# A change to a kernel

A Trainium2 kernel in raw Bass for eight cores. Each change is traced through the code before it is run; then its result is given, and at the end why.

## The inputs

From the reference program:

~~~python
D_MODEL = 1024
BATCH = 8
SEQ = 2048
DEPTH = 2
DEC_BATCH = 128
DEC_SEQ = 1
PAST_LEN = 16384
PAGE_SIZE = 128
N_MIXERS = 2
N_LAYERS_A = (DEPTH + 1) // 2
N_LAYERS_B = DEPTH // 2
D_FF = 2816
CONV_A_WIDTH = 31
CONV_B_WIDTH = 3
RMS_EPS = 1e-6
LN_EPS = 1e-5
FFN_RES_WEIGHT = 0.5
kernel_name = "hybrid_conformer_shortconv_decoder_step"
def setup_inputs(seed: int = 0) -> dict:
    key = jax.random.key(seed)
    ks = iter(jax.random.split(key, 32))
    f32 = jnp.float32
    D = D_MODEL
    def nrm(shape, scale):
        return jax.random.normal(next(ks), shape, f32) * scale
    def gain(shape):
        return 1.0 + 0.02 * jax.random.normal(next(ks), shape, f32)
    return {
        "x_prompt": nrm((BATCH, SEQ, D), 1.0),
        "x_sample": nrm((DEC_BATCH, DEC_SEQ, D), 1.0),
        "state_conv_a": nrm((N_LAYERS_A, DEC_BATCH, CONV_A_WIDTH - 1, D), 1.0),
        "state_conv_b": nrm((N_LAYERS_B, DEC_BATCH, CONV_B_WIDTH - 1, D), 1.0),
        "ffn1_norm": gain((DEPTH, D)),
        "ffn1_w_gate": nrm((DEPTH, D, D_FF), D ** -0.5),
        "ffn1_w_up": nrm((DEPTH, D, D_FF), D ** -0.5),
        "ffn1_w_down": nrm((DEPTH, D_FF, D), D_FF ** -0.5),
        "mix_norm": gain((DEPTH, D)),
        "ffn2_norm": gain((DEPTH, D)),
        "ffn2_w_gate": nrm((DEPTH, D, D_FF), D ** -0.5),
        "ffn2_w_up": nrm((DEPTH, D, D_FF), D ** -0.5),
        "ffn2_w_down": nrm((DEPTH, D_FF, D), D_FF ** -0.5),
        "final_norm": gain((D,)),
        "a_w_pw1": nrm((N_LAYERS_A, D, 2 * D), D ** -0.5),
        "a_b_pw1": nrm((N_LAYERS_A, 2 * D), 0.02),
        "a_w_dw": nrm((N_LAYERS_A, CONV_A_WIDTH, D), CONV_A_WIDTH ** -0.5),
        "a_b_dw": nrm((N_LAYERS_A, D), 0.02),
        "a_ln_g": gain((N_LAYERS_A, D)),
        "a_ln_b": nrm((N_LAYERS_A, D), 0.02),
        "a_w_pw2": nrm((N_LAYERS_A, D, D), D ** -0.5),
        "a_b_pw2": nrm((N_LAYERS_A, D), 0.02),
        "b_w_in": nrm((N_LAYERS_B, D, 3 * D), D ** -0.5),
        "b_w_conv": nrm((N_LAYERS_B, CONV_B_WIDTH, D), CONV_B_WIDTH ** -0.5),
        "b_w_out": nrm((N_LAYERS_B, D, D), D ** -0.5),
    }
~~~

## The kernel

This version passes the check below. Parts that the changes do not touch are left out, as marked.

~~~python
import collections
import contextlib
import numpy as np
import concourse.bass as bass
import concourse.mybir as mybir
from concourse.bass_utils import run_bass_kernel_spmd
F32 = mybir.dt.float32
BF16 = mybir.dt.bfloat16
U8 = mybir.dt.uint8
I16 = mybir.dt.int16
U32 = mybir.dt.uint32
AF = mybir.ActivationFunctionType
# ... lines 13 to 17 left out
SEQ = 2048
NSAMP = 16
TT = SEQ + NSAMP
KC = 8
# ... lines 22 to 24 left out
NT = len(TILES)
# ... lines 26 to 45 left out
C_BDW8 = 416
# ... lines 47 to 49 left out
PH = 8
PW = SEQ // PH
PAIRS = 4
# ... lines 53 to 55 left out
TAPW = 8 * NTAP * 32
# ... lines 57 to 60 left out
DG_SLOTS = 4
NSLOT = 6
SLOT_ELEMS = 2048
HB_W = 2080
O_X = 0
O_XN = O_X + KC * TT * 4
O_HB = O_XN + KC * TT * 2
O_WR = O_HB + KC * HB_W * 2
O_CONST = O_WR + NSLOT * SLOT_ELEMS * 2
O_SEL = O_CONST + NCONST * 4
O_ONES = O_SEL + 64
O_ST = O_ONES + 256
O_RS = O_ST + 4096
O_SQ = O_RS + 4096
O_S = O_SQ + 8192
O_CB = O_S
O_DG = O_CB + 16384
# ... lines 78 to 98 left out
NORM_AFTER_UPDATE = {2: 1, 3: 2, 6: 3, 9: 4, 10: 5, 13: 6}
NORM_GAIN = [C_FFN1N[0], C_MIXN[0], C_FFN2N[0], C_FFN1N[1], C_MIXN[1], C_FFN2N[1], C_FINN]
# ... lines 101 to 109 stand in the diff
        self.name = name
        self.step = step
# ... lines 112 to 117 left out
    def up(self, *key):
        self.total += self.step
        self.clock[self.by] = self.clock.get(self.by, 0) + self.step
        assert self.value.setdefault(key, self.total) == self.total, (self.name, key)
        self.place[key] = self.clock[self.by]
        return self.handle, self.step
    def at(self, *key):
        return self, self.value.get(key, self.step), self.place.get(key, self.step)
# ... lines 126 to 128 left out
    def new(self, *marks):
        out = []
        for mark in marks:
            if mark is None:
                continue
            sig, value, place = mark
            if self.covered.get(sig.by, 0) < place:
                self.covered[sig.by] = place
                out.append((sig.handle, value))
        return out
    def must(self, mark):
        sig, value, place = mark
        self.covered[sig.by] = max(self.covered.get(sig.by, 0), place)
        return sig.handle, value
# ... lines 143 to 151 left out
    for cp in range(4):
# ... lines 153 to 156 left out
    for half in range(2):
# ... lines 158 to 160 left out
    for cp in range(4):
        for kind in "chb":
# ... lines 163 to 167 left out
class Order:
# ... lines 169 to 187 left out
    def queue_norm(self, n, ti, rest=0):
# ... lines 189 to 222 left out
        bank = self.stat()
# ... lines 224 to 258 left out
        for i, (j, ti) in enumerate(order):
# ... lines 260 to 276 left out
        for ti in range(NT):
# ... lines 278 to 289 left out
    def ffn(self, f, hold=3):
        rate = 4 if f == 1 else 2
        for gi, (j0, n) in enumerate(FFN_GROUPS):
# ... lines 293 to 309 left out
            else:
                yield from self.tiled_final_stage("down", FFN_FIRST_UPDATE[f] + gi, (f, gi))
                for mp in range(4):
# ... lines 313 to 340 stand in the diff
        yield "state_in", 0
        yield "state_in", 1
        for i in range(DG_SLOTS):
            yield "taps", i
        for cp in range(4):
            for it, (cc, ti) in enumerate(FIRST_ORDER if cp == 0 else NORMAL_ORDER):
                c = cp * 2 + cc
                yield from self.need(ti)
                yield "pw1", c, ti, self.bank(), self.bank(), self.st()
                yield from self.pump(3, hold=cp == 0 and it < 3)
# ... lines 351 to 358 stand in the diff
        yield ("nap",)
# ... lines 360 to 366 stand in the diff
            yield "conv", i, b
            if DG_SLOTS <= i + 3 < NITEM:
                yield "taps", i + 3
# ... lines 370 to 425 stand in the diff
                self.nbanks = 6
                for half in range(2):
                    yield "refill", ("zs", half), ("z_relay", PAIRS - 1, half)
            for m in range(KC):
# ... lines 430 to 438 stand in the diff
                    yield from tail_step((ti - 1) * KC + m)
                yield from self.pump(1)
# ... lines 441 to 452 left out
        for ti in range(NT):
# ... lines 454 to 457 left out
        for cp in range(KC // 2):
# ... lines 459 to 493 left out
SLOT, FOLLOWS = ring_slots()
# ... lines 495 to 500 left out
def emit(nc, signals):
    def din(name, shape):
        return nc.dram_tensor(name, list(shape), F32, kind="ExternalInput").ap()
    def dout(name, shape):
        return nc.dram_tensor(name, list(shape), F32, kind="ExternalOutput").ap()
# ... lines 506 to 521 left out
    nap = dout("nap", [D, 30])
    nas = dout("nas", [D, NSAMP * 30])
# ... lines 524 to 529 stand in the diff
    w_down = [w_f1d[0], w_f2d[0], w_f1d[1], w_f2d[1]]
    xsrc = xT.rearrange("(c p) t -> p c t", p=128)
# ... lines 532 to 534 left out
    psum = es.enter_context(nc.psum_tensor("ps", [128, 8, 512], F32))
    def view(off, shape, dt):
        isz = 4 if dt in (F32, U32) else 2
        n = int(np.prod(shape))
        v = arena[:, off:off + n * isz].bitcast(dt)
        if len(shape) == 2:
            return v.rearrange("p (a b) -> p a b", a=shape[0])
        if len(shape) == 3:
            return v.rearrange("p (a b c) -> p a b c", a=shape[0], b=shape[1])
        return v
    X = view(O_X, [KC, TT], F32)
    XN = view(O_XN, [KC, TT], BF16)
    HB = view(O_HB, [KC, HB_W], BF16)
    WR = view(O_WR, [NSLOT, SLOT_ELEMS], BF16)
    CONST = view(O_CONST, [NCONST], F32)
    ONES = view(O_ONES, [128], BF16)
    ST = view(O_ST, [2, 512], F32)
# ... lines 552 to 561 left out
    DG = view(O_DG, [DG_SLOTS, TAPW], BF16)
# ... lines 563 to 580 left out
    SBI = view(O_SB + 2112, [KC, NSAMP * 2], F32)
    TAS = view(O_SB + 3136, [NSAMP], F32)
# ... lines 583 to 592 stand in the diff
        return CONST[:, c0:c0 + n]
    clock = {}
    def signal(by, name, step=1):
        sig = signals.setdefault(name, Signal(by, name, step))
        sig.bind(es.enter_context(nc.semaphore(name)), clock)
        return sig
    def landing(name):
        return signal(name, name, 16)
# ... lines 601 to 606 stand in the diff
    sa_in = [landing("sa_in%d" % s) for s in range(2)]
# ... lines 608 to 613 stand in the diff
    stored = landing("stored")
    in_summed = signal("pe", "in_summed")
# ... lines 616 to 619 left out
    pw1ed = signal("pe", "pw1ed")
    convolved = signal("pe", "convolved")
# ... lines 622 to 626 left out
    behind = {"products": produced, "down": downed, "pw1": pw1ed, "pw2": pw2ed, "in_proj": projected, "bout": bouted}
# ... lines 628 to 630 left out
    rooted = signal("act", "rooted")
    silued = signal("act", "silued")
# ... lines 633 to 638 stand in the diff
    last_u = signal("act", "last_u")
    tap2_done = signal("act", "tap2_done")
# ... lines 641 to 660 left out
    sample_squared = signal("pool", "sample_squared")
# ... lines 662 to 686 left out
        for upd, after in NORM_AFTER_UPDATE.items():
# ... lines 688 to 691 left out
        t0, w = TILES[ti]
# ... lines 693 to 699 left out
    def root_of(n, ti, bank):
        w = TILES[ti][1]
        return RS[:, 1, 0:w] if split_norm(n, ti) else psum[:, bank, 0:w]
    def norm_ring(n):
        return {0: SQ0, 2: SQA}.get(n, SQF)
    def norm_acc(n, ti):
        if n == 0 and ti == 3:
            return ACCB3
        if n == 2 and ti % 2 == 0:
# ... lines 709 to 725 stand in the diff
        return cpair(i).rearrange("p a (h t) -> p (a h) t", h=2)
    def zs_part(half):
        return WR[:, SLOT["zs", half], :].rearrange("p (c t) -> p c t", c=KC)
    def last_phases(ti):
        t0 = TILES[ti][0]
        return [q for q in range(PH) if t0 <= (q + 1) * PW - 4 < t0 + prompt_part(ti)]
    def v_end(c, ti):
        return v_made.at(c, ti, "samples" if ti == NT - 1 else last_phases(ti)[-1])
# ... lines 734 to 736 left out
        return TILES[ti][1] if ti < NT - 1 else LASTP
    def tensor(e):
# ... lines 739 to 744 stand in the diff
                for x in early[:-1]:
                    e.wait_ge(*x)
                mm = e.matmul(psum[:, b, 0:w], lhs, rhs, start=(k == 0), stop=(k == len(terms) - 1))
                for x in early[-1:]:
                    mm._wait_ge(*x)
            if done is not None:
                mm.then_inc(*done)
        def xn_terms(unit, half, n, ti, first):
# ... lines 753 to 756 left out
        def unit_mark(unit, half=1):
# ... lines 758 to 762 left out
        for what, *a in Order().whole():
# ... lines 764 to 796 left out
            elif what == "down":
# ... lines 798 to 802 left out
                first = [freed.get(b), gated.at(f, j0 + n - 1, ti), unit_mark(ud)]
# ... lines 804 to 814 left out
            elif what == "pw1":
# ... lines 816 to 818 left out
                group(ba, w, xn_terms(ua, c % 2, 1, ti, [unit_mark(ua), freed.get(ba)]), None)
                group(bg, w, xn_terms(ug, c % 2, 1, ti, [unit_mark(ug), freed.get(bg)]), pw1ed.up(c, ti))
                freed[bg] = sigmoided.at(c, ti)
                freed[ba] = v_end(c, ti)
            elif what == "conv":
# ... lines 824 to 830 stand in the diff
                    for j in range(n):
                        for g in range(4):
                            mm = e.matmul(psum[32 * g:32 * g + 32, b, h * PW:(h + 1) * PW], DGW[:, sl * 8 + h * 4 + g, j, :],
                                          V8[:, (2 * cp + h) * 8 + half * 4 + g, VPAD - j:VPAD - j + PW],
                                          start=(j == 0), stop=(j == n - 1), tile_position=(0, 32 * g))
                            if h == 0 and j == 0 and g == 0:
# ... lines 837 to 843 stand in the diff
                s1b, s2b = ln_banks(q)
                early = new(*((freed.get(s1b), freed.get(s2b)) if c == 0 else ()), sel_set.at(0), ln_squared.at(i))
                for x in early:
                    e.wait_ge(*x)
                for bk, mv, c_first in ((s1b, CBB, 1), (s2b, CQ, 0)):
                    if bk == s1b and c % 2 == 0:
                        continue
                    cols = half_cols(mv[:, i % 4, :])
                    for h in range(2):
                        for g in range(4):
                            mm = e.matmul(psum[32 * g:32 * g + 32, bk, 0:PW], SEL, cols[:, h, :], start=(c == c_first and h == 0),
                                          stop=(c == KC - 1 and h == 1), tile_position=(0, 32 * g))
                mm.then_inc(*ln_summed.up(i))
                if c == KC - 1:
                    freed[s1b] = z_centred.at(i - 1)
                    freed[s2b] = z_scaled.at(i - 1)
# ... lines 860 to 866 stand in the diff
                ti, m, b = a
# ... lines 868 to 876 stand in the diff
                freed[b] = updated.at(PW2_UPDATE, m, ti)
            elif what == "in_proj":
                kind, c, ti, b = a
                unit = ("bin", kind, c // 2)
                group(b, TILES[ti][1], xn_terms(unit, c % 2, 4, ti, [unit_mark(unit), freed.get(b)]), projected.up(kind, c, ti))
                if kind == "c":
                    freed[b] = c_copied.at(c, ti)
                elif kind == "h":
# ... lines 885 to 887 left out
            elif what == "bout":
                m, ti, b = a
                t0, w = TILES[ti]
                unit = ("bout", m // 2)
                wv = slot_view(unit)
                first = [freed.get(b), y_made.at(KC - 1, ti, "tile" if ti < NT - 1 else "samples"), unit_mark(unit)]
# ... lines 894 to 896 left out
    def scalar(e):
        waits = Waits()
        new, must = waits.new, waits.must
# ... lines 900 to 907 left out
        for what, *a in Order().whole():
# ... lines 909 to 918 left out
            elif what == "square":
# ... lines 920 to 936 left out
                if m >= 3 and on_pool(n, ti, m - 3):
                    c = m - 3
                    e.activation(out=X[:, c, t0:t0 + w], in_=X[:, c, t0:t0 + w], func=AF.Copy, scale=ccol(NORM_GAIN[n] + c))._wait_ge(
                        *must(squared.at(n, ti, c))).then_inc(*gained.up(c))
            elif what == "norm_root":
# ... lines 942 to 945 left out
                e.activation(out=RS[:, 0, 0:w], in_=psum[:, bank, 0:w], func=AF.Ln, scale=1.0 / D, bias=ccol(C_EPS_RMS))._wait_ge(
# ... lines 947 to 949 left out
                e.activation(out=root_of(n, ti, bank), in_=RS[:, 0, 0:w], func=AF.Exp, scale=-0.5)._wait_ge(
# ... lines 951 to 959 left out
            elif what == "gate":
# ... lines 961 to 964 left out
                e.activation(out=ST[:, s, 0:w], in_=psum[:, bg, 0:w], func=AF.Silu)._wait_ge(
                    *must(produced.at(f, j, ti))).then_inc(*silued.up(f, j, ti))
                st_freed[s] = gated.at(f, j, ti)
            elif what == "pw1":
# ... lines 969 to 972 left out
                e.activation(out=ST[:, s, 0:w], in_=psum[:, bg, 0:w], func=AF.Sigmoid, bias=ccol(C_BPW1 + 8 + c), scale=1.0)._wait_ge(
                    *must(pw1ed.at(c, ti))).then_inc(*sigmoided.up(c, ti))
                st_freed[s] = v_end(c, ti)
            elif what == "sample_conv":
                (c,) = a
                sl = c % 2
                e.activation(out=SO[:, :, 0:29], in_=SA[:, sl, :, 1:30], func=AF.Copy)._wait_ge(
                    *must(sample_conved.at(c, 1))).then_inc(*state_shifted.up(c, 0))
                e.activation(out=SO[:, :, 29], in_=VS[:, c, :], func=AF.Copy)._wait_ge(
                    *must(v_made.at(c, NT - 1, "samples"))).then_inc(*state_shifted.up(c, 1))
            elif what == "conv_start":
                for x in new(st_freed[0], st_freed[1], squares_read):
# ... lines 985 to 998 stand in the diff
                    e.wait_ge(*x)
                e.activation(out=MV[:, 0, 0:w], in_=psum[:, s1b, 0:w], func=AF.Square, scale=1.0 / D)._wait_ge(
                    *must(sample_summed.at(a[0][1]) if key == "samples" else ln_summed.at(key * KC + KC - 1))).then_inc(*mean_squared.up(key))
                sample_mean_read = variance.at(key)
            elif what in ("ln_root", "sample_root"):
                key, w, s2b = (a[0], PW, ln_banks(a[0])[1]) if what == "ln_root" else ("samples", NSAMP, a[0][1])
                for x in new(roots_free):
                    e.wait_ge(*x)
                e.activation(out=RS[:, 0, 0:w], in_=MV[:, 1, 0:w], func=AF.Ln, scale=1.0, bias=ccol(C_EPS_LN))._wait_ge(
                    *must(variance.at(key))).then_inc(*logged.up("ln", key))
                e.activation(out=psum[:, s2b, 0:w], in_=RS[:, 0, 0:w], func=AF.Exp, scale=-0.5)._wait_ge(
                    *must(logged.at("ln", key))).then_inc(*rooted.up("ln", key))
                roots_free = rooted.at("ln", key)
            elif what == "z_silu":
                (i0,) = a
# ... lines 1014 to 1020 stand in the diff
                        e.activation(out=zs_part(half)[:, c, :], in_=half_cols(cslot(i))[:, h, :], func=AF.Silu,
                                     bias=ccol(C_LNB8 + c * 2 + half), scale=ccol(C_LNG8 + c * 2 + half))._wait_ge(
                            *must(z_scaled.at(i0))).then_inc(*ln_silued.up(i, h))
            elif what == "sample_norm":
                e.activation(out=XN[:, :, SEQ:SEQ + NSAMP], in_=CSB, func=AF.Silu)._wait_ge(
                    *must(sample_normed.at(3))).then_inc(*ln_silued.up("samples"))
            elif what == "a_end":
                st_freed = [ln_silued.at(20, 1), ln_silued.at(21, 1)]
                after_a = sample_mean_read
            elif what == "u":
# ... lines 1031 to 1034 left out
                e.activation(out=ST[:, s, 0:w], in_=psum[:, bc, 0:w], func=AF.Copy)._wait_ge(
                    *must(projected.at("c", c, ti))).then_inc(*c_copied.up(c, ti))
                st_freed[s] = u_made.at(c, ti, "tile" if ti < NT - 1 else "samples")
            elif what == "u_states":
# ... lines 1039 to 1041 left out
                e.activation(out=UBL[:, c, :], in_=UR[:, c % 2, PW * (PH - 1) - 1:SEQ:PW], func=AF.Copy)._wait_ge(
                    *must(u_made.at(c, NT - 1, "tile"))).then_inc(*last_u.up(c, 0))
                e.activation(out=SBO4[:, c, :, 0], in_=SBI4[:, c, :, 1], func=AF.Copy)
                e.activation(out=SBO4[:, c, :, 1], in_=US[:, c, :], func=AF.Copy)._wait_ge(
                    *must(u_made.at(c, NT - 1, "samples"))).then_inc(*last_u.up(c, 1))
            elif what == "short_conv":
# ... lines 1048 to 1055 left out
                e.activation(out=t_of(c), in_=UR[:, c % 2, :], func=AF.Copy, scale=WCB[:, c, 2:3])._wait_ge(
# ... lines 1057 to 1059 left out
                e.activation(out=TAS, in_=US[:, c, :], func=AF.Copy, scale=WCB[:, c, 2:3])._wait_ge(
                    *must(u_made.at(c, NT - 1, "samples"))).then_inc(*tap2_done.up(c, 1))
    def vector(e):
        waits = Waits()
        new, must = waits.new, waits.must
        squares_read = None
        mean_read = None
        e.memset(ONES, 1.0).then_inc(*ones_set.up(0))
        for what, *a in Order().whole():
# ... lines 1069 to 1081 left out
            elif what == "gate":
# ... lines 1083 to 1085 left out
                e.tensor_tensor(out=HB[:, jj, t0:t0 + w], in0=ST[:, s, 0:w], in1=psum[:, bu, 0:w], op=ALU.mult)._wait_ge(
                    *must(silued.at(f, j, ti))).then_inc(*gated.up(f, j, ti))
            elif what == "down":
# ... lines 1089 to 1093 left out
                e.scalar_tensor_tensor(out=X[:, m, t0:t0 + w], in0=psum[:, b, 0:w], scalar=0.5, in1=X[:, m, t0:t0 + w],
                                       op0=ALU.mult, op1=ALU.add)._wait_ge(
# ... lines 1096 to 1101 left out
            elif what == "pw1":
# ... lines 1103 to 1107 left out
                e.scalar_tensor_tensor(out=VST[:, c % 4, t0:t0 + wp], in0=psum[:, ba, 0:wp], scalar=ccol(C_BPW1 + c),
                                       in1=ST[:, s, 0:wp], op0=ALU.add, op1=ALU.mult)._wait_ge(
                    *must(sigmoided.at(c, ti))).then_inc(*v_made.up(c, ti, "tile"))
                for q in last_phases(ti):
                    o = (q + 1) * PW - 4 - t0
                    e.scalar_tensor_tensor(out=VLAST[:, c, :, q], in0=psum[:, ba, o:o + 4], scalar=ccol(C_BPW1 + c),
                                           in1=ST[:, s, o:o + 4], op0=ALU.add, op1=ALU.mult).then_inc(*v_made.up(c, ti, q))
                if ti == NT - 1:
                    e.scalar_tensor_tensor(out=VS[:, c, :], in0=psum[:, ba, wp:wp + NSAMP], scalar=ccol(C_BPW1 + c),
                                           in1=ST[:, s, wp:wp + NSAMP], op0=ALU.add, op1=ALU.mult).then_inc(*v_made.up(c, ti, "samples"))
            elif what == "sample_conv":
                (c,) = a
                sl = c % 2
                for x in new(sa_in[sl].at(c), nas_out.at(c - 1) if c else None):
                    e.wait_ge(*x)
                e.tensor_tensor(out=SO[:, :, :], in0=SA[:, sl], in1=WDW[:, c, 0:30].unsqueeze(1).broadcast_to([128, NSAMP, 30]),
                                op=ALU.mult).then_inc(*sample_conved.up(c, 0))
                e.tensor_reduce(out=TA_S, in_=SO[:, :, :], axis=AX.X, op=ALU.add)._wait_ge(
                    *must(sample_conved.at(c, 0))).then_inc(*sample_conved.up(c, 1))
                e.scalar_tensor_tensor(out=TB_S, in0=VS[:, c, :], scalar=WDW[:, c, 30:31], in1=TA_S, op0=ALU.mult, op1=ALU.add)._wait_ge(
                    *must(sample_conved.at(c, 1))).then_inc(*sample_conved.up(c, 2))
                e.tensor_scalar(out=CSB[:, c, :], in0=TB_S, scalar1=ccol(C_BDW + c), scalar2=None, op0=ALU.add)._wait_ge(
                    *must(sample_conved.at(c, 2))).then_inc(*sample_conved.up(c, 3))
# ... lines 1131 to 1136 stand in the diff
                                       op0=ALU.mult, op1=ALU.subtract)._wait_ge(*must(mean_squared.at(key))).then_inc(*variance.up(key))
            elif what == "z_mean":
                (i,) = a
                s1b = ln_banks(CONV_ITEMS[i][0])[0]
                e.scalar_tensor_tensor(out=pair_quarters(i), in0=psum[:, s1b:s1b + 1, 0:PW].broadcast_to([128, 4, PW]), scalar=-1.0 / D,
                                       in1=pair_quarters(i), op0=ALU.mult, op1=ALU.add).then_inc(*z_centred.up(i))
            elif what == "z_root":
# ... lines 1144 to 1150 left out
            elif what == "sample_norm":
                (banks,) = a
                bc = [128, KC, NSAMP]
                e.scalar_tensor_tensor(out=CSB, in0=psum[:, banks[0]:banks[0] + 1, 0:NSAMP].broadcast_to(bc), scalar=-1.0 / D, in1=CSB,
                                       op0=ALU.mult, op1=ALU.add)._wait_ge(*must(rooted.at("ln", "samples"))).then_inc(*sample_normed.up(0))
                e.tensor_tensor(out=CSB, in0=CSB, in1=psum[:, banks[1]:banks[1] + 1, 0:NSAMP].broadcast_to(bc), op=ALU.mult)._wait_ge(
# ... lines 1157 to 1159 left out
                e.tensor_tensor(out=CSB, in0=CSB, in1=CONST[:, C_LNB:C_LNB + KC].unsqueeze(2).broadcast_to(bc), op=ALU.add)._wait_ge(
                    *must(sample_normed.at(2))).then_inc(*sample_normed.up(3))
            elif what == "pw2_update":
# ... lines 1163 to 1166 left out
                e.scalar_tensor_tensor(out=X[:, m, t0:t0 + w], in0=psum[:, b, 0:w], scalar=ccol(C_BPW2 + m), in1=X[:, m, t0:t0 + w],
                                       op0=ALU.add, op1=ALU.add)._wait_ge(*must(pw2ed.at(ti, m))).then_inc(*updated.up(PW2_UPDATE, m, ti))
            elif what == "u":
# ... lines 1170 to 1175 left out
                e.tensor_tensor(out=UR[:, ub, t0:t0 + wp], in0=ST[:, s, 0:wp], in1=psum[:, bh, 0:wp], op=ALU.mult)._wait_ge(
                    *must(projected.at("h", c, ti))).then_inc(*u_made.up(c, ti, "tile"))
                if ti == NT - 1:
                    for x in new(sb_in.at(0)):
                        e.wait_ge(*x)
                    e.tensor_tensor(out=US[:, c, :], in0=ST[:, s, wp:wp + NSAMP], in1=psum[:, bh, wp:wp + NSAMP],
                                    op=ALU.mult).then_inc(*u_made.up(c, ti, "samples"))
            elif what == "short_conv":
# ... lines 1184 to 1188 left out
                e.scalar_tensor_tensor(out=TR[:, PW:SEQ], in0=u[:, 0:SEQ - PW], scalar=WCB[:, c, 1:2], in1=TR[:, PW:SEQ],
                                       op0=ALU.mult, op1=ALU.add)._wait_ge(*must(tap2_done.at(c, 0)))
                e.scalar_tensor_tensor(out=TR[:, 1:PW], in0=u[:, (PH - 1) * PW:PH * PW - 1], scalar=WCB[:, c, 1:2], in1=TR[:, 1:PW],
                                       op0=ALU.mult, op1=ALU.add).then_inc(*short_conved.up(c, "tap1"))
                e.scalar_tensor_tensor(out=TR4[:, 0:2, 1:PW], in0=u4[:, PH - 2:PH, 0:PW - 1], scalar=WCB[:, c, 0:1], in1=TR4[:, 0:2, 1:PW],
                                       op0=ALU.mult, op1=ALU.add)._wait_ge(*must(short_conved.at(c, "tap1")))
                e.scalar_tensor_tensor(out=TR[:, 2 * PW:SEQ], in0=u[:, 0:SEQ - 2 * PW], scalar=WCB[:, c, 0:1], in1=TR[:, 2 * PW:SEQ],
                                       op0=ALU.mult, op1=ALU.add).then_inc(*short_conved.up(c))
                e.scalar_tensor_tensor(out=TBS, in0=SBI4[:, c, :, 1], scalar=WCB[:, c, 1:2], in1=TAS, op0=ALU.mult, op1=ALU.add)._wait_ge(
                    *must(tap2_done.at(c, 1))).then_inc(*sample_short.up(c, 0))
                e.scalar_tensor_tensor(out=TSS[:, c, :], in0=SBI4[:, c, :, 0], scalar=WCB[:, c, 0:1], in1=TBS, op0=ALU.mult,
                                       op1=ALU.add)._wait_ge(*must(sample_short.at(c, 0))).then_inc(*sample_short.up(c, 1))
# ... lines 1201 to 1213 left out
            elif what == "bout":
# ... lines 1215 to 1218 left out
                e.tensor_tensor(out=X[:, m, t0:t0 + w], in0=psum[:, b, 0:w], in1=X[:, m, t0:t0 + w], op=ALU.add)._wait_ge(
                    *must(bouted.at(m, ti))).then_inc(*updated.up(BOUT_UPDATE, m, ti))
    def gpsimd(e):
        waits = Waits()
        new = waits.new
# ... lines 1224 to 1226 left out
        ln_read = [None] * 4
        def load_unit(u):
            if u[0] == "zs":
                return
            e.dma_start(out=slot_view(u), in_=unit_source(u)).then_inc(*unit_in[SLOT[u]].up(u))
        for x in new(x_in[0, 0].at(0)):
            e.wait_ge(*x)
        for half in range(2):
# ... lines 1235 to 1240 left out
        for ti in range(2, NT):
# ... lines 1242 to 1244 left out
        for what, *a in Order().whole():
            if what == "square":
# ... lines 1247 to 1256 left out
                last = m == (KC - 3 if split_norm(n, ti) else KC - 1)
# ... lines 1258 to 1265 left out
                e.tensor_tensor(out=out[:, 0:w], in0=other[:, 0:w], in1=mine[:, 0:w], op=ALU.add).then_inc(*added.up(n, ti, m))
# ... lines 1267 to 1277 left out
                n, ti, bank = a
                acc_read[norm_acc(n, ti) is not ACCB] = norm_summed.at(n, ti)
# ... lines 1280 to 1288 stand in the diff
                            in_=wtaps[4 * k:4 * k + 4].rearrange("i p m -> (i p) m")).then_inc(*taps_cast[k].up(0))
# ... lines 1290 to 1296 stand in the diff
                e.tensor_tensor(out=CQ[:, r, :], in0=cslot(i), in1=cslot(i), op=ALU.mult).then_inc(*ln_squared.up(i))
                ln_read[r] = ln_summed.at(i)
            elif what == "sample_squares":
# ... lines 1300 to 1302 left out
                e.tensor_tensor(out=CQ_S, in0=CSB, in1=CSB, op=ALU.mult).then_inc(*sample_squared.up(0))
    def sync(e):
        waits = Waits()
        new = waits.new
        load_x(e, 0)
        e.dma_start(out=CONST, in_=consts).then_inc(*consts_in.up(0))
        for what, *a in Order().whole():
# ... lines 1310 to 1312 left out
            elif what == "pw1":
                c, ti, ba, bg, s = a
                rows = slice(c * 128, (c + 1) * 128)
                if c == KC - 1 and ti == NT - 2:
                    for x in new(v_made.at(c, ti, "tile")):
                        e.wait_ge(*x)
                    e.dma_start(out=vb[rows, 0:HEAD], in_=VST[:, c % 4, 0:HEAD]).then_inc(*relay_head.up(0))
                if ti == NT - 1:
                    t0 = HEAD if c == KC - 1 else 0
# ... lines 1322 to 1331 stand in the diff
                q, half = a
# ... lines 1333 to 1343 stand in the diff
                    e.wait_ge(*x)
                e.dma_start(out=nas[c * 128:(c + 1) * 128, :], in_=SO.rearrange("p s k -> p (s k)")).then_inc(*nas_out.up(c))
# ... lines 1346 to 1350 left out
            elif what == "relay_in":
                (c,) = a
                vbc = vb[c * 128:(c + 1) * 128, :].rearrange("(g r) (q t) -> q r g t", g=8, q=PH)
                for q in range(PH):
                    for x in new(relay_head.at(0) if c == KC - 1 and q * PW < HEAD else relay_out[c].at(0)):
                        e.wait_ge(*x)
                    e.dma_start(out=V8[16 * q:16 * q + 16, c * 8:c * 8 + 8, VPAD:VW], in_=vbc[q]).then_inc(*relay_in[c].up(q))
# ... lines 1358 to 1418 left out
def _pack_taps(inp):
# ... lines 1420 to 1423 left out
    for i, (pair, _) in enumerate(CONV_ITEMS):
        cp, half = conv_part(i)
# ... lines 1426 to 1439 left out
def _run(inp, trace=False):
# ... lines 1441 to 1445 left out
    taps = _pack_taps(inp)
# ... lines 1447 to 1457 left out
    for b in range(NCORES):
        sl = slice(b * NSAMP, (b + 1) * NSAMP)
# ... lines 1460 to 1471 left out
def kernel(**inputs):
# ... lines 1473 to 1480 left out
    for b, r in enumerate(res.results):
        sl = slice(b * NSAMP, (b + 1) * NSAMP)
# ... lines 1483 to 1490 left out
~~~

## The check

Each version is built for the chip and then run in the instruction-level simulator with its race detector on. The run must end, and the outputs must be finite and agree with the reference within bounds. A version can fail by a data race, a semaphore race, a deadlock, NaN or inf, wrong values, a read of memory that it has not written, or a refusal by the build. The simulator fills memory that was never written with NaN and refuses most reads of bytes that still belong to an earlier tile. The race detector takes semaphore waits and drains, with what follows from them, as order. Queue order serves between TensorE's matmuls and transposes, except in the row-tile case below; on another engine it does not order a compute instruction's write after an earlier compute instruction's read, whatever the distance. It also counts as data races, when nothing orders them, two engines on one PSUM bank and 32-partition quadrant, reads included; two matmuls from different row tiles of one tiling mode into one bank and quadrant; and two Pool instructions in which different Q7 cores both read or both write the same 16 partitions, the cores being counted from each operand's start partition. A wait on an engine's compute instruction covers its earlier compute instructions. Most reads of SBUF or PSUM bytes last written under another tensor's name are refused, padding included.

## Change 1, to the kernel above

~~~diff
--- before.py
+++ after.py
@@ -101,9 +101,13 @@
 FINAL = 6
 CONV_ITEMS = [(q, k) for q in range(PAIRS) for k in range(KC)]
 NITEM = len(CONV_ITEMS)
+FIRST_PARTS = [(0, 0), (0, 1), (1, 0), (1, 1), (2, 0), (3, 0), (2, 1), (3, 1)]
+RING = 14
+LAG = 3
+EARLY_TAPS = 8
 def conv_part(i):
     q, k = CONV_ITEMS[i]
-    return (k // 2, k % 2) if q == 0 else (k % 4, k // 4)
+    return FIRST_PARTS[k] if q == 0 else (k % 4, k // 4)
 class Signal:
     def __init__(self, by, name, step=1):
         self.by = by
@@ -313,28 +317,25 @@
                     yield "refill", (f, "down", j0, mp), ("down", f, gi, KC - 1, NT - 1)
     def ln_vector(self, q, c):
         i0 = q * KC
-        if c == 2:
+        if c == 3:
+            yield "ln_root", q
             yield "z_mean", i0
-        elif c == 3:
+        elif c == 4:
             yield "z_mean", i0 + 2
             yield "z_root", i0
-        elif c == 4:
+        elif c == 5:
             yield "z_root", i0 + 2
-        elif c in (5, 7):
-            yield "z_mean", i0 + (4 if c == 5 else 6)
         elif c in (6, 8):
-            yield "z_root", i0 + (4 if c == 6 else 6)
+            yield "z_mean", i0 + (4 if c == 6 else 6)
+        elif c in (7, 9):
+            yield "z_root", i0 + (4 if c == 7 else 6)
     def ln_scalar(self, q, c):
-        if c == 2:
-            yield "ln_root", q
-        elif c in (3, 4, 6, 8):
-            yield "z_silu", q * KC + {3: 0, 4: 2, 6: 4, 8: 6}[c]
+        if c in (4, 5, 7, 9):
+            yield "z_silu", q * KC + {4: 0, 5: 2, 7: 4, 9: 6}[c]
     def z_relay(self, q, c):
-        if c == 6 and q > 0:
+        if c == (8 if q == 0 else 6):
             yield "z_relay", q, 0
-        elif c == 9:
-            if q == 0:
-                yield "z_relay", q, 0
+        elif c == 10:
             yield "z_relay", q, 1
     def mixer_a(self):
         yield ("a_start",)
@@ -351,8 +352,8 @@
                 if ti == NT - 1:
                     if c == KC - 1:
                         yield "relay_in", c
-                    yield "sample_conv", c
                     if c < KC - 1:
+                        yield "sample_conv", c
                         yield "relay_in", c
             yield "refill", ("pw1", "a", cp), ("pw1", c, NT - 1)
             yield "refill", ("pw1", "g", cp), ("pw1", c, NT - 1)
@@ -360,7 +361,7 @@
         self.nbanks = 4
         self.next_bank = 0
         yield ("conv_start",)
-        pw2_at = {20: 0, 21: 1, 22: 2, 23: 3, 25: 4, 27: 5, 29: 6, 31: 7}
+        pw2_at = {22: 0, 23: 1, 24: 2, 25: 3, 27: 4, 28: 5, 30: 6, 31: 7}
         update = None
         for i, (q, c) in enumerate(CONV_ITEMS):
             b = self.bank()
@@ -370,56 +371,53 @@
             if update is not None:
                 yield update
                 update = None
-            lq, lc = (q - 1, c) if c >= 2 else (q - 2, c + KC)
+            lq, lc = (q - 1, c) if c >= LAG else (q - 2, c + KC)
             if lq >= 0:
                 yield from self.ln_vector(lq, lc)
-            if i == 1:
+            if i == 4:
                 yield ("sample_squares",)
-            elif i == 5:
+            elif i == 8:
                 sb = self.bank(), self.bank()
                 yield "sample_sum", sb
                 yield "sample_mean_square", sb
                 yield "sample_var", sb
                 yield "sample_root", sb
-            elif i == 6:
+            elif i == 9:
                 yield "sample_norm", sb
             yield "evict", i, b
             yield "ln_square", i
+            if i == 2:
+                yield "sample_conv", KC - 1
             if lq >= 0:
                 yield from self.ln_scalar(lq, lc)
                 yield from self.z_relay(lq, lc)
-            if i >= 2:
-                yield "ln_sum", i - 2
-            if c == 1 and q > 0:
+            if i >= LAG:
+                yield "ln_sum", i - LAG
+            if c == LAG - 1 and q > 0:
                 yield "ln_mean_square", q - 1
                 yield "ln_var", q - 1
             if i in pw2_at:
                 b2 = self.bank()
                 yield "pw2", 0, pw2_at[i], b2
                 update = "pw2_update", 0, pw2_at[i], b2
-        tail_ln = {3: 2, 4: 3, 6: 4, 7: 5, 8: 6, 9: 7, 10: 8}
         def tail_step(k):
-            if k == 0:
-                yield from self.ln_vector(PAIRS - 2, 8)
-                yield from self.ln_scalar(PAIRS - 2, 8)
-                yield "z_relay", PAIRS - 2, 1
-                yield "ln_sum", NITEM - 2
-            elif k == 1:
+            if k < 2:
+                yield from self.ln_vector(PAIRS - 2, 8 + k)
+                yield from self.ln_scalar(PAIRS - 2, 8 + k)
+                if k == 1:
+                    yield "z_relay", PAIRS - 2, 1
+                yield "ln_sum", NITEM - LAG + k
+            elif k == 2:
                 yield "ln_sum", NITEM - 1
                 yield "ln_mean_square", PAIRS - 1
                 yield "ln_var", PAIRS - 1
-                yield from self.ln_scalar(PAIRS - 1, 2)
-            elif k in tail_ln:
-                yield from self.ln_vector(PAIRS - 1, tail_ln[k])
-                if k > 3:
-                    yield from self.ln_scalar(PAIRS - 1, tail_ln[k])
-                if k == 6:
-                    yield "z_relay", PAIRS - 1, 0
-                elif k == 10:
-                    yield "z_relay", PAIRS - 1, 1
+            elif k < 10:
+                yield from self.ln_vector(PAIRS - 1, k)
+                yield from self.ln_scalar(PAIRS - 1, k)
+                if k in (5, 9):
+                    yield "z_relay", PAIRS - 1, k // 9
         yield update
         sums = {(2, 3): 0, (3, 2): 1, (4, 1): 2, (4, 7): 3}
-        tail_squares = {3: (0, 1), 4: (2, 3), 5: (4,), 6: (5, 6), 7: (7,)}
         nxt = NORM_AFTER_UPDATE[PW2_UPDATE]
         for ti in range(1, NT):
             if ti == 3:
@@ -430,9 +428,14 @@
                 b = self.bank()
                 yield "pw2", ti, m, b
                 yield "pw2_update", ti, m, b
-                todo = [(ti, m)]
                 if ti == 1:
-                    todo = [(0, c) for c in range(KC)] if m == 0 else [(1, c) for c in tail_squares.get(m, ())]
+                    todo = [(0, 2 * (m - 4)), (0, 2 * (m - 4) + 1)] if m >= 4 else []
+                elif ti == 2:
+                    todo = [(1, m)]
+                elif ti == 3:
+                    todo = [(2 + (2 * m + i) // KC, (2 * m + i) % KC) for i in range(2)] if m < KC - 1 else [(3, 6), (3, 7)]
+                else:
+                    todo = [(ti, m)]
                 for tt, c in todo:
                     yield "square", nxt, tt, c
                 if ti < 3:
@@ -524,6 +527,7 @@
     nbp = dout("nbp", [D, 2])
     nbs = dout("nbs", [D, NSAMP * 2])
     vb = nc.dram_tensor("vb", [D, SEQ], BF16, kind="Internal").ap()
+    zb = nc.dram_tensor("zb", [PAIRS * 2, 128, KC * PW], BF16, kind="Internal").ap()
     tb = nc.dram_tensor("tb", [NITEM, 128, TAPW], BF16, kind="Internal").ap()
     w_gate = [w_f1g[0], w_f2g[0], w_f1g[1], w_f2g[1]]
     w_up = [w_f1u[0], w_f2u[0], w_f1u[1], w_f2u[1]]
@@ -583,10 +587,10 @@
     TBS = view(O_SB + 3200, [NSAMP], F32)
     SBI4 = SBI.rearrange("p c (s k) -> p c s k", k=2)
     SBO4 = SBO.rearrange("p c (s k) -> p c s k", k=2)
-    C4 = view(O_SQ, [2, 512], F32)
     CBB = XN[:, 0:4, 1536:2048]
     CQ = XN[:, 4:8, 1536:2048]
-    MV = view(O_SQ + 4096, [2, 512], F32)
+    MV = view(O_SQ + 6144, [2, PW], F32)
+    C4 = view(O_RS + 2048, [4, 512], F32)
     WDW = CONST[:, C_WDW:C_WDW + KC * CA_W].rearrange("p (c k) -> p c k", c=KC)
     WCB = CONST[:, C_WCB:C_WCB + KC * CB_W].rearrange("p (c k) -> p c k", c=KC)
     def ccol(c0, n=1):
@@ -601,6 +605,7 @@
     consts_in = landing("consts_in")
     taps_cast = [landing("taps_cast%d" % k) for k in range(8)]
     taps_in = [landing("taps_in%d" % s) for s in range(DG_SLOTS)]
+    taps_first = [landing("taps_first%d" % s) for s in range(DG_SLOTS)]
     x_in = {(ti, j): landing("x_in%d_%d" % (ti, j)) for ti in range(NT) for j in range(X_PIECES[ti])}
     half_in = [landing("half_in%d" % v) for v in range(2)]
     unit_in = [landing("unit_in%d" % s) for s in range(NSLOT)]
@@ -608,6 +613,7 @@
     sb_in = landing("sb_in")
     relay_out = [landing("relay_out%d" % c) for c in range(KC)]
     relay_head = landing("relay_head")
+    z_out = [[landing("z_out%d_%d" % (q, half)) for half in range(2)] for q in range(PAIRS)]
     z_in = [[landing("z_in%d_%d" % (q, half)) for half in range(2)] for q in range(PAIRS)]
     relay_in = [landing("relay_in%d" % c) for c in range(KC)]
     nas_out = landing("nas_out")
@@ -633,6 +639,7 @@
     sigmoided = signal("act", "sigmoided")
     state_shifted = signal("act", "state_shifted")
     evicted = signal("act", "evicted")
+    evicted_too = signal("dve", "evicted_too")
     mean_squared = signal("act", "mean_squared")
     ln_silued = signal("act", "ln_silued")
     c_copied = signal("act", "c_copied")
@@ -709,17 +716,27 @@
             return ACCB0
         return ACCB
     def cslot(i):
-        s_ = i % 12
+        s_ = i % RING
         if s_ < 8:
             return CB[:, s_, :]
         return ST[:, s_ - 8, :] if s_ < 10 else C4[:, s_ - 10, :]
     def cpair(i):
-        s_ = i % 12
+        s_ = i % RING
         if s_ < 8:
             return CB[:, s_:s_ + 2, :]
-        return ST if s_ == 8 else C4
+        return ST if s_ == 8 else C4[:, s_ - 10:s_ - 8, :]
     def ln_banks(q):
         return (6, 7) if q % 2 == 0 else (4, 5)
+    def on_vector(i):
+        return i % 4 == 3
+    def evicted_all(i):
+        return [evicted_too.at(i, 1) if on_vector(i) else evicted.at(i, 1)]
+    def evict_bias(i, h):
+        cp, half = conv_part(i)
+        return ccol(C_BDW8 + (2 * cp + h) * 2 + half)
+    def slot_free(i):
+        return [relay_head.at(0) if i == 6 else None, relay_out[4 + i // 2].at(0) if i < 8 else None,
+                ln_silued.at(i - RING, 1) if i >= RING else None]
     def half_cols(cols):
         return cols.rearrange("p (h t) -> p h t", h=2)
     def pair_quarters(i):
@@ -739,6 +756,7 @@
         waits = Waits()
         new = waits.new
         freed = {}
+        freed_too = {}
         def group(b, w, terms, done):
             for k, (lhs, rhs, marks) in enumerate(terms):
                 early = new(*marks)
@@ -824,7 +842,7 @@
                 i, b = a
                 cp, half = conv_part(i)
                 sl, n = i % DG_SLOTS, JTAPS[CONV_ITEMS[i][0]]
-                early = new(freed.get(b), taps_in[sl].at(i), relay_in[2 * cp].at(PH - 1), relay_in[2 * cp + 1].at(PH - 1))
+                early = new(freed.get(b), freed_too.get(b), (taps_first if i < EARLY_TAPS else taps_in)[sl].at(i), relay_in[2 * cp].at(PH - 1), relay_in[2 * cp + 1].at(PH - 1))
                 for x in early[:-1]:
                     e.wait_ge(*x)
                 for h in range(2):
@@ -837,7 +855,7 @@
                                 for x in early[-1:]:
                                     mm._wait_ge(*x)
                 mm.then_inc(*convolved.up(i))
-                freed[b] = evicted.at(i, 1)
+                freed[b], freed_too[b] = evicted_all(i)[0], None
             elif what == "ln_sum":
                 (i,) = a
                 q, c = CONV_ITEMS[i]
@@ -860,7 +878,7 @@
             elif what == "sample_sum":
                 (banks,) = a
                 for bk, mv in zip(banks, (CBB_S, CQ_S)):
-                    group(bk, NSAMP, [(ONES, mv[:, c, :], [sample_squared.at(0), freed.get(bk)] if c == 0 else []) for c in range(KC)],
+                    group(bk, NSAMP, [(ONES, mv[:, c, :], [sample_squared.at(0), freed.get(bk), freed_too.get(bk)] if c == 0 else []) for c in range(KC)],
                           sample_summed.up(bk))
                     freed[bk] = sample_normed.at(1)
             elif what == "pw2":
@@ -868,9 +886,9 @@
                 t0, w = TILES[ti]
                 unit = ("pw2", m // 2)
                 wv = slot_view(unit)
-                first = [freed.get(b)]
+                first = [freed.get(b), freed_too.get(b)]
                 for q in PW2_NEEDS[ti]:
-                    first += [ln_silued.at("samples")] if q == PAIRS else [z_in[q][0].at(7), z_in[q][1].at(7)]
+                    first += [ln_silued.at("samples")] if q == PAIRS else [z_in[q][0].at(1), z_in[q][1].at(1)]
                 first += [unit_mark(unit)]
                 group(b, w, [(wv[:, k, m % 2 * 128:m % 2 * 128 + 128], XN[:, k, t0:t0 + w], first if k == 0 else [])
                              for k in range(KC)], pw2ed.up(ti, m))
@@ -985,14 +1003,12 @@
                     e.wait_ge(*x)
             elif what == "evict":
                 i, b = a
-                for x in new(relay_head.at(0) if i == 6 else None, relay_out[4 + i // 2].at(0) if i < 8 else None,
-                             ln_silued.at(i - 12, 1) if i >= 12 else None):
-                    e.wait_ge(*x)
-                cp, half = conv_part(i)
-                for h in range(2):
-                    e.activation(out=half_cols(cslot(i))[:, h, :], in_=psum[:, b, h * PW:(h + 1) * PW], func=AF.Identity,
-                                 bias=ccol(C_BDW8 + (2 * cp + h) * 2 + half), scale=1.0)._wait_ge(
-                        *must(convolved.at(i))).then_inc(*evicted.up(i, h))
+                if not on_vector(i):
+                    for x in new(*slot_free(i)):
+                        e.wait_ge(*x)
+                    for h in range(2):
+                        e.activation(out=half_cols(cslot(i))[:, h, :], in_=psum[:, b, h * PW:(h + 1) * PW], func=AF.Identity,
+                                     bias=evict_bias(i, h), scale=1.0)._wait_ge(*must(convolved.at(i))).then_inc(*evicted.up(i, h))
             elif what in ("ln_mean_square", "sample_mean_square"):
                 key, w, s1b = (a[0], PW, ln_banks(a[0])[0]) if what == "ln_mean_square" else ("samples", NSAMP, a[0][0])
                 for x in new(sample_mean_read):
@@ -1014,7 +1030,7 @@
                 for i in (i0, i0 + 1):
                     q = CONV_ITEMS[i][0]
                     cp, half = conv_part(i)
-                    for x in new(z_in[q - 1][half].at(7) if q else pw1ed.at(KC - 1, NT - 1)):
+                    for x in new(z_out[q - 1][half].at(0) if q else pw1ed.at(KC - 1, NT - 1)):
                         e.wait_ge(*x)
                     for h in range(2):
                         c = 2 * cp + h
@@ -1131,6 +1147,14 @@
             elif what == "conv_start":
                 for x in new(squares_read):
                     e.wait_ge(*x)
+            elif what == "evict":
+                i, b = a
+                if on_vector(i):
+                    for x in new(*slot_free(i)):
+                        e.wait_ge(*x)
+                    for h in range(2):
+                        e.tensor_scalar(out=half_cols(cslot(i))[:, h, :], in0=psum[:, b, h * PW:(h + 1) * PW], scalar1=evict_bias(i, h),
+                                        scalar2=None, op0=ALU.add)._wait_ge(*must(convolved.at(i))).then_inc(*evicted_too.up(i, h))
             elif what in ("ln_var", "sample_var"):
                 key, w, s2b = (a[0], PW, ln_banks(a[0])[1]) if what == "ln_var" else ("samples", NSAMP, a[0][1])
                 e.scalar_tensor_tensor(out=MV[:, 1, 0:w], in0=psum[:, s2b, 0:w], scalar=1.0 / D, in1=MV[:, 0, 0:w],
@@ -1280,9 +1304,15 @@
             elif what == "refill":
                 unit, last = a
                 if unit in FOLLOWS:
-                    for x in new(z_in[last[1]][last[2]].at(7) if unit[0] == "zs" else behind[last[0]].at(*last[1:])):
+                    for x in new(z_out[last[1]][last[2]].at(0) if unit[0] == "zs" else behind[last[0]].at(*last[1:])):
                         e.wait_ge(*x)
                     load_unit(FOLLOWS[unit])
+            elif what == "taps" and a[0] < EARLY_TAPS:
+                (i,) = a
+                sl = i % DG_SLOTS
+                for x in new(taps_cast[i // 4].at(0), convolved.at(i - DG_SLOTS) if i >= DG_SLOTS else None):
+                    e.wait_ge(*x)
+                e.dma_start(out=DG[:, sl, :], in_=tb[i]).then_inc(*taps_first[sl].up(i))
             elif what == "cast_taps":
                 (k,) = a
                 e.dma_start(out=tb[4 * k:4 * k + 4].rearrange("i p m -> (i p) m"),
@@ -1290,7 +1320,7 @@
             elif what == "ln_square":
                 (i,) = a
                 r = i % 4
-                for x in new(evicted.at(i, 1), ln_read[r]):
+                for x in new(*evicted_all(i), ln_read[r]):
                     e.wait_ge(*x)
                 if i % 2 == 1:
                     e.tensor_tensor(out=CBB[:, r, :], in0=cslot(i - 1), in1=cslot(i), op=ALU.add)
@@ -1322,10 +1352,10 @@
                     for x in new(v_made.at(c, ti, "tile"), v_zeroed.at(0)):
                         e.wait_ge(*x)
                     e.dma_start(out=vb[rows, t0:], in_=VST[:, c % 4, t0:]).then_inc(*relay_out[c].up(0))
-            elif what == "taps":
+            elif what == "taps" and a[0] >= EARLY_TAPS:
                 (i,) = a
                 sl = i % DG_SLOTS
-                for x in new(taps_cast[i // 4].at(0), convolved.at(i - DG_SLOTS) if i >= DG_SLOTS else None):
+                for x in new(taps_cast[i // 4].at(0), convolved.at(i - DG_SLOTS)):
                     e.wait_ge(*x)
                 e.dma_start(out=DG[:, sl, :], in_=tb[i]).then_inc(*taps_in[sl].up(i))
             elif what == "z_relay":
@@ -1333,11 +1363,14 @@
                 last = [i for i in range(NITEM) if CONV_ITEMS[i][0] == q and conv_part(i)[1] == half][-1]
                 for x in new(ln_silued.at(last, 1)):
                     e.wait_ge(*x)
-                for g in range(4):
-                    for ph in range(2):
-                        p0, t0 = 32 * g + 16 * ph, (2 * q + ph) * PW
-                        e.dma_start(out=XN[half * 64 + g * 16:half * 64 + g * 16 + 16, :, t0:t0 + PW],
-                                    in_=zs_part(half)[p0:p0 + 16]).then_inc(*z_in[q][half].up(2 * g + ph))
+                e.dma_start(out=zb[2 * q + half], in_=WR[:, SLOT["zs", half], :]).then_inc(*z_out[q][half].up(0))
+                by_channel = zb[2 * q + half].rearrange("(g ph r) n -> ph g r n", g=4, ph=2)
+                for x in new(z_out[q][half].at(0)):
+                    e.wait_ge(*x)
+                for ph in range(2):
+                    t0 = (2 * q + ph) * PW
+                    e.dma_start(out=XN[half * 64:half * 64 + 64, :, t0:t0 + PW],
+                                in_=by_channel[ph].rearrange("g r (c t) -> g r c t", c=KC)).then_inc(*z_in[q][half].up(ph))
             elif what == "sample_conv":
                 (c,) = a
                 for x in new(state_shifted.at(c, 1)):
~~~

### Trace

1. The diff, in order:
- Conv order: `FIRST_PARTS`, `RING = 14`, `LAG = 3`, `EARLY_TAPS = 8`.
- `ln_vector`, `ln_scalar`, `z_relay` retimed; `ln_root` goes to ACT ahead of the eviction.
- `sample_conv` of chunk 7 moves to item 2, sample statistics to items 4, 8 and 9, `pw2_at` later.
- Tail steps and norm squares are rescheduled.
- New DRAM `zb`; `C4` [4,512] at `O_RS + 2048`; `MV` [2,256] at `O_SQ + 6144`.
- New semaphores `taps_first`, `z_out`, `evicted_too`.
- Items with i%4 == 3 are evicted by DVE.
- Pool loads taps 0-7.
- Z relay bounces through `zb`, with two loads in place of eight.

2. Space. `C4` is 4*512*4 = 8192 bytes, from O_RS+2048 to O_RS+10240. Since `O_SQ = O_RS + 4096`, this is the upper 2 KiB of RS plus O_SQ..O_SQ+6144. `MV` is 2048 bytes, ending at O_SQ+8192 = O_S. They do not overlap. `RS[:, 0, 0:PW]` stays below `C4`.
The earlier norm used SQ. Both evicting engines wait on `squares_read` at `conv_start`; every eviction also waits on `convolved`, and PE reached the convs after consuming XN. SQ readers are therefore ordered.

3. Ring. Does item i find its slot free? Item 14 needs `ln_silued(0,1)`, emitted at lc=4 of q=0, item 12. Item 16 needs item 2, silued at item 13; item 20 needs item 6, at item 17; item 22 needs item 8, at item 20; item 28 needs item 14, at item 25; item 30 needs item 16, at item 28. Each producer comes earlier on ACT, so there is no cycle.

4. DVE eviction of item 7. `slot_free(7)` gives `relay_out[7]` but not `relay_head`, while the head DMA may read bytes of `VST[:, 3, 1024:]`. Formerly ACT waited for the head at item 6. Is DVE unordered with it? DVE waits on `convolved.at(7)`; conv_part(7) is (3,1), so PE waited on `relay_in[7].at(PH-1)`. Those DMAs were issued after sync waited `relay_head`, starting at q=0. The semaphore chain closes the race.

5. Unchanged `a_end`: `st_freed = [ln_silued.at(20, 1), ln_silued.at(21, 1)]`. With 14 slots, ST last holds items 22 and 23, so these marks are stale. Can the next gate's Silu overwrite ST early? It also waits on `produced`, from a matmul issued after pw2 on PE. PE has by then waited on both halves of `z_in[2]` and `z_in[3]`, which follow `ln_silued` of every item. TensorE matmuls complete in order, as the Trainium skill's tensor page states. The order holds by that path, despite the stale names.

6. PSUM. Conv sets `freed[b]` to `evicted_too` or `evicted` as fits, so bank reuse waits on the right engine. At item 8, conv takes bank 0 and the sample sums 1 and 2; conv 11 returns to bank 1 and waits `sample_normed(1)`, emitted at item 9. LN banks of q are re-entered by `ln_sum` at item (q+2, 3), while the last `z_mean` and `z_root` fall at (q+2, 0) and (q+2, 1). ACT's read of s1b precedes DVE's through `mean_squared`. `tensor_scalar` on DVE with a PSUM fp32 input, a [128,1] scalar and fp32 SBUF output is legal.

7. Pool squares. `ln_square(i)` waits `*evicted_all(i)`; for odd i the partner i-1 was waited one item earlier. The four-deep CBB/CQ ring needs `ln_summed(i-4)`; with LAG 3, `ln_sum(i-4)` is issued at item i-1, so there is no deadlock.

8. Taps. Slot 0 on `taps_first` counts 16 for item 0 and 32 for item 4; the second DMA follows `convolved(0)`, hence PE's wait for 16. Item 8 uses `taps_in[0]` at 16, issued after `convolved(4)`. No semaphore carries two DMAs in flight. Pool now waits on `taps_cast`, which Pool itself issues; the yield of `cast_taps` is in left-out lines, and no printed mixer line puts it later.

9. Z relay. The store to `zb[2q+half]` is [128,2048] bf16 from a 2048-element slot. Sync waits `z_out` before reading back, so DRAM read-after-write is ordered. `(g ph r)` with r=16 gives row 32g+16ph+r, the old `p0`; destination row half*64+16g+r also matches. The source has shape [4,16,8,256] and the destination [64,8,256]: 131072 elements each, in the same traversal order. Would the builder object to the differing rank? No printed line settles it. The destination's partition stays in dim 0, as the SBUF page of the Trainium skill asks.
PE waits `z_in.at(1)`, value 32, both DMAs. Slot overwrites wait `z_out`, the store that read the slot. For q=3 the loads land on CBB/CQ columns 1536:2048, after all `ln_sum` of q=3 through variance and silu.

10. Relay timing. For q=0, half 0 ends at item 5 (silued lc=7, relayed lc=8), and half 1 at item 7 (lc=9, relayed lc=10). For later q, half 0 ends at k=3 (lc=5, relayed lc=6). Tail: k=5 gives half 0 and k=9 gives 9//9 = 1. First pw2 at item 22 follows the q=0 relay at item 18.

11. LN pipeline. `ln_var(q)` comes at c=2 and `ln_root` at c=3 on ACT; `z_root` at c=4 follows it. Reuse of MV is ordered by `variance` and `mean_squared`; sample use at item 8 precedes q=0 at item 10 and is waited through `sample_mean_read`.

12. Sample conv 7 at item 2 precedes `sample_squares` at item 4 on Pool. SO and SA addresses are in left-out lines; `C4` is first written at item 10.

13. Squares. Tile 0: m=4..7, two each. Tile 1: eight during ti=2. During ti=3, m=0..3 gives tile 2 and m=4..7 gives (3,0) to (3,7), each after its `pw2_update`. All 40 appear in chunk order, before sums at (2,3), (3,2), (4,1), (4,7) for tiles 0-3. The address of `SQA` is left out; the old squares began at m=0, while old `C4` and `MV` in SQ were still live.

14. Weighing: no printed access lacks an order. The riskiest new access is DVE's write of item 7 over the head-relay bytes, closed by PE's `relay_in[2 * cp + 1].at(PH - 1)`; next is the rank of the relay load. A pass is expected, with a build refusal or an unseen overlap as the remaining doubt.

Verdict before the run: it passes the check (chance of passing: 68 in 100).

### Result

The version passed the check. It also gave the right result on a Trainium2 chip.

## Why change 1 passed

A near version failed with a data race:

~~~text
PsumBankConflict: PSUM bank conflict (core 0): Activation READ(ps) and the earlier DVE READ(ps) both use PSUM bank 1, partitions 0-31, and nothing orders them: the earlier instruction is DVE instruction #454 and engine Activation is only synchronized with DVE instructions through #453.
[cut]
~~~

From that version to this one (the hunks that bear on the fault; 3 others are left out):

~~~diff
--- before.py
+++ after.py
@@ -727,8 +728,8 @@
     def ln_banks(q):
         return (6, 7) if q % 2 == 0 else (4, 5)
-    def on_vector(i, h):
-        return i % 2 == 1 and h == 1
+    def on_vector(i):
+        return i % 4 == 3
     def evicted_all(i):
-        return [evicted.at(i, 0), evicted_too.at(i) if on_vector(i, 1) else evicted.at(i, 1)]
+        return [evicted_too.at(i, 1) if on_vector(i) else evicted.at(i, 1)]
     def evict_bias(i, h):
         cp, half = conv_part(i)
@@ -855,5 +856,5 @@
                                     mm._wait_ge(*x)
                 mm.then_inc(*convolved.up(i))
-                freed[b], freed_too[b] = evicted_all(i)
+                freed[b], freed_too[b] = evicted_all(i)[0], None
             elif what == "ln_sum":
                 (i,) = a
@@ -1003,8 +1004,8 @@
             elif what == "evict":
                 i, b = a
-                for x in new(*slot_free(i)):
-                    e.wait_ge(*x)
-                for h in range(2):
-                    if not on_vector(i, h):
+                if not on_vector(i):
+                    for x in new(*slot_free(i)):
+                        e.wait_ge(*x)
+                    for h in range(2):
                         e.activation(out=half_cols(cslot(i))[:, h, :], in_=psum[:, b, h * PW:(h + 1) * PW], func=AF.Identity,
                                      bias=evict_bias(i, h), scale=1.0)._wait_ge(*must(convolved.at(i))).then_inc(*evicted.up(i, h))
@@ -1149,10 +1150,10 @@
             elif what == "evict":
                 i, b = a
-                for h in range(2):
-                    if on_vector(i, h):
-                        for x in new(*slot_free(i)):
-                            e.wait_ge(*x)
+                if on_vector(i):
+                    for x in new(*slot_free(i)):
+                        e.wait_ge(*x)
+                    for h in range(2):
                         e.tensor_scalar(out=half_cols(cslot(i))[:, h, :], in0=psum[:, b, h * PW:(h + 1) * PW], scalar1=evict_bias(i, h),
-                                        scalar2=None, op0=ALU.add)._wait_ge(*must(convolved.at(i))).then_inc(*evicted_too.up(i))
+                                        scalar2=None, op0=ALU.add)._wait_ge(*must(convolved.at(i))).then_inc(*evicted_too.up(i, h))
             elif what in ("ln_var", "sample_var"):
                 key, w, s2b = (a[0], PW, ln_banks(a[0])[1]) if what == "ln_var" else ("samples", NSAMP, a[0][1])
~~~

The easiest place to break is the split of convolution evictions between ScalarE and VectorE. Both wait on `convolved.at(i)` and on `slot_free(i)`, and neither waits on the other, so for one item nothing would order them with each other. What keeps this right is `return i % 4 == 3` in `on_vector(i)`, used as `if not on_vector(i):` on ScalarE and `if on_vector(i):` on VectorE. One engine reads both halves of an item's bank, and `evicted_all(i)` names that engine's signal for the next matmul into the bank.

The near version used `i % 2 == 1 and h == 1`. For an odd item ScalarE read half 0 and VectorE half 1 of one bank, on the same partitions, after the same matmuls. The message reports such a pair: two reads of bank 1, partitions 0-31, unordered. It names neither item; likely they are the two halves of one odd item, since bank 1 first holds item 1.

The deciding rule is the check's: two engines on one PSUM bank and 32-partition quadrant count as a data race when nothing orders them, reads included. It makes no exception for disjoint columns, which the two halves are. The Trainium skill's PSUM page agrees: ScalarE-read with VectorE-read raises the collision error, and colliding readers mostly get wrong data. No chip run of the near version is shown.

The trace in hindsight. The outcome follows from steps 3 to 11, but the main risk was only half met. Step 6 checks bank reuse through `freed[b]` and never asks whether two engines read one bank for one item. Step 14 calls item 7's write over the relay bytes "The riskiest new access"; that write is closed as step 4 says, but the bank split is the place where the near version failed.

Step 8's "No semaphore carries two DMAs in flight" holds for the taps and is false for `z_in[q][half]`, which gets two loads back to back; the wait at `at(1)` is for the full 32. Steps 5, 8, 12 and 13 lean on left-out lines. The pass settles the load's differing rank, and in the simulator the SO, SA and SQA overlaps.

To carry over. When eviction of a PSUM bank is shared between ScalarE and VectorE, check that no bank and quadrant is read by both without a wait between them, even at different columns.
